# A change to a kernel

A Trainium2 kernel in raw Bass. Each change is traced through the code before it is run; then its result is given, and at the end why.

## The inputs

From the reference program:

~~~python
D_MODEL = 1024
BATCH = 1
SEQ = 256
DEPTH = 2
HEAD_DIM = 64
CHUNK = 64
FOX_HEADS = 4
FOX_BLOCK = 128
GLA_HEADS = 4
GLA_LOWRANK = 16
GLA_TAU = 16.0
RET_HEADS = 4
ROPE_THETA = 10000.0
SSD_HEADS = 8
SSD_GROUPS = 2
SSD_STATE = 64
SSD_CONV = 4
SSD_INNER = SSD_HEADS * HEAD_DIM
SSD_CONV_CH = SSD_INNER + 2 * SSD_GROUPS * SSD_STATE
FOX_W = FOX_HEADS * HEAD_DIM
GLA_W = GLA_HEADS * HEAD_DIM
RET_W = RET_HEADS * HEAD_DIM
N_BRANCH = 4
FFN_HIDDEN = ((8 * D_MODEL + 3 * 256 - 1) // (3 * 256)) * 256
NORM_EPS = 1e-6
IN_SPLITS = (FOX_W, FOX_W, FOX_W, FOX_HEADS,
             GLA_W, GLA_W, GLA_W, GLA_LOWRANK, GLA_W,
             RET_W, RET_W, RET_W, RET_W,
             SSD_INNER, SSD_CONV_CH, SSD_HEADS,
             N_BRANCH * D_MODEL)
N_IN = sum(IN_SPLITS)
N_BRANCHES = 4
BRANCH_WIDTH = D_MODEL // N_BRANCHES
MOBA_HEADS = 4
MOBA_HEAD_DIM = BRANCH_WIDTH // MOBA_HEADS
MOBA_BLOCK = 256
MOBA_TOPK = 3
Q_BLOCK = 128
CONV_WIDTH = 3
DIFF_HEADS = 4
def setup_inputs(seed=0):
    out = dict(first_inputs(seed))
    for name, value in second_inputs(seed + 1).items():
        if name != "x":
            out[name + "_2"] = value
    return out
def setup_inputs(seed=0):
    import zlib
    import numpy as np
    out = dict(_drawn_inputs(seed))
    spreads = {}
    factors = {'fox_qn': 3.825,
     'fox_kn': 5.695,
     'gla_norm': 2.858,
     'ret_norm': 2.851,
     'ssd_conv_b': 3.059,
     'diff_lambda_2': 2.89,
     'ssd_norm': 2.985,
     'diff_subln_g_2': 3.668,
     'pool_scale_2': 2.999,
     'ffn_norm_g_2': 2.861}
    for name, (base, spread) in spreads.items():
        noise = np.random.default_rng([zlib.crc32(name.encode()), seed]).standard_normal(out[name].shape)
        drawn = base * np.exp(spread * noise) if base else spread * noise
        out[name] = jnp.asarray(drawn.astype(out[name].dtype))
    for name, factor in factors.items():
        out[name] = (out[name] * factor).astype(out[name].dtype)
    return out
~~~

## The kernel

This version passes the check below. Parts that the changes do not touch are left out, as marked.

~~~python
import math
from contextlib import ExitStack
import numpy as np
import concourse.bass as bass
from concourse import mybir
F32 = mybir.dt.float32
F32R = mybir.dt.float32r
I32 = mybir.dt.int32
U32 = mybir.dt.uint32
ALU = mybir.AluOpType
ACT = mybir.ActivationFunctionType
AX = mybir.AxisListType.X
P = 128
D = 1024
S = 256
KT = D // P
NT = S // P
L1 = 2
HD = 64
RH = 4
# ... lines 21 to 26 stand in the diff
HI = 3
BIG = 3.0e38
# ... lines 29 to 36 left out
def constants():
    a = np.arange(P)
    j, t = a[:, None], a[None, :]
    parts = [
# ... lines 41 to 49 left out
        ("half", (j // 64 == np.arange(2)[None]) * 1.0),
# ... lines 51 to 56 stand in the diff
    for name, m in parts:
        CST[name] = (at, m.shape[1])
        at += m.shape[1]
    return np.concatenate([m.astype(np.float32) for _, m in parts], 1)
# ... lines 61 to 93 left out
def program(nc, a, out, stop=99):
    ctx = ExitStack()
    with ctx:
# ... lines 97 to 101 left out
        top = [base + (-base) % 64]
        def sb(name, shape, dtype=F32, at=None):
            size = int(np.prod(shape[1:])) * 4
            if at is None:
                at = top[0]
                top[0] += size + (-size) % 32
                assert top[0] <= base + room, (name, top[0] - base, room)
            return nc.alloc_sbuf_tensor_at(name, shape, dtype, offset=at)
        ring_at = top[0]
        raw = sb("raw", [P, RAW, 2048])
        lo = sb("w_lo", [P, RAW, 2048], F32R, at=ring_at)
        hi = sb("w_hi", [P, HI, 2048], F32R)
        xhi = sb("xhi", [P, 10, S], F32R)
        xlo = sb("xlo", [P, 10, S], F32R)
        x = sb("x", [P, NT, D])
        u_at = top[0]
# ... lines 118 to 120 left out
        ghi = sb("ghi", [P, 2, NT, P], F32R, at=u_at)
# ... lines 122 to 127 stand in the diff
        fgain = sb("fgain", [P, D], at=g_at + 16384)
        NC = max(v[0] + v[1] for v in CST.values())
        cst = sb("cst", [P, NC])
        def C(name, lo_=0, n=None):
            at, w = CST[name]
            return cst[:, at + lo_:at + (w if n is None else lo_ + n)]
        cols1 = sb("cols1", [P, L1, 60])
        cols2 = sb("cols2", [P, L1, 25])
# ... lines 136 to 141 left out
        nstat = sb("nstat", [P, 8])
# ... lines 143 to 151 left out
        E = sb("E", [P, 6, 256])
# ... lines 153 to 166 left out
        top[0] = type1_at
        router = sb("router", [P, KT, NE])
        wgrp = sb("wgrp", [64, L1, 4, 64])
        biasT = sb("biasT", [P, 8, S])
# ... lines 171 to 179 stand in the diff
        plT = sb("plT", [64, 4, S], at=u_at + 4 * 2560 + 2048)
        onehot = sb("onehot", [33, 384], at=g_at + 24576)
# ... lines 182 to 193 stand in the diff
        X = [4, 5, 6, 7]
        scratch = nc.dram_tensor("bias_rows", (8, 384), F32, kind="Internal").ap()
        def sem(name):
            return ctx.enter_context(nc.semaphore(name))
        full = [sem(f"bank_full{i}") for i in range(8)]
        free = [sem(f"bank_free{i}") for i in range(8)]
        raw_full = [sem(f"raw_full{i}") for i in range(RAW)]
        hi_ready = sem("hi_ready")
        lo_ready = sem("lo_ready")
        w_used = sem("w_used")
        x_loaded, cst_loaded, par_loaded = sem("x_loaded"), sem("cst_loaded"), sem("par_loaded")
        par2_loaded, rows_out, bias_in, fgain_in, stored = (sem(n) for n in
            ("par2_loaded", "bias_rows_out", "bias_in", "final_gain_in", "stored"))
# ... lines 207 to 213 stand in the diff
                     conv_out=3, conv_exp=3, xbc=3, ssd_c=1, ssd_x=1, cb=1, ssd_p=8, ssd_dx=2, z_exp=1, y_ssd=1,
# ... lines 215 to 217 left out
        T = {name: sem(name) for name in STEPS}
        def at(name, l, n=1):
            return l * STEPS[name] + n
        uses, fulls = [0] * 8, [0] * 8
        USE, FULL, CH, FFB = {}, {}, {}, {}
        def claim(key, *banks, streamed=False):
            for b in banks:
                uses[b] += 1
                USE[key, b] = uses[b]
                if not streamed:
                    fulls[b] += 1
                    FULL[key, b] = fulls[b]
        phases = []
# ... lines 231 to 235 left out
        phases = phases[:2 * stop]
        c = ffb = 0
        XREADY = []
        last_x = None
        for k in phases:
# ... lines 241 to 246 left out
            if k[0] in ("mix1", "mix2"):
# ... lines 248 to 263 left out
                last_x = [(b, USE[(k, "out"), b] + 1) for b in range(4)]
            else:
                J = FFJ[k[0]]
# ... lines 267 to 283 stand in the diff
            return USE[key, b] + 1
        def fl(key, b):
# ... lines 286 to 294 stand in the diff
            dn(0, 0, 4)
            n = (J - 3) // 2
# ... lines 297 to 302 left out
            for j in range(1 + 2 * n, J - 1):
                u0(j + 1, 0, 2 + 3 * j)
# ... lines 305 to 312 stand in the diff
            def slot(c, it=0, eo=0, per=0):
                if c >= RAW:
                    sp.wait_ge(w_used, c - RAW + 1 + 6 * it + per * eo)
                return c % RAW
# ... lines 317 to 332 left out
            def feed_forward(c0, J, wa, wb, wd, eo=0, per=0):
                va, vb = (w.rearrange("(k p) n -> p k n", p=P) for w in (wa, wb))
                def up(j, it, c, k0):
                    s = slot(c0 + c, it, eo, per)
                    dst = raw[:, s, :].rearrange("p (k n) -> p k n", k=4)
                    f = j * FB + it * (2 * FB)
                    sp.dma_start(dst[:, :, 0:FB], va[:, k0:k0 + 4, bass.ds(f, FB)]).then_inc(raw_full[s], 16)
                    sp.dma_start(dst[:, :, FB:2 * FB], vb[:, k0:k0 + 4, bass.ds(f, FB)]).then_inc(raw_full[s], 16)
                def down(j, it, c):
                    s = slot(c0 + c, it, eo, per)
                    for i in range(2):
                        f = j * FB + i * P + it * (2 * FB)
                        sp.dma_start(raw[:, s, 1024 * i:1024 * i + 1024], wd[bass.ds(f, P), :]).then_inc(raw_full[s], 16)
                walk(sp, J, lambda j, it, c: up(j, it, c, 0), lambda j, it: None,
                     lambda j, it, c: up(j, it, c, 4), down)
            for k in phases:
# ... lines 349 to 366 left out
                elif k[0] == "ffn1":
                    feed_forward(c0, FFJ[k[0]], a["w_ffn_in"][l][:, 0:FH1], a["w_ffn_in"][l][:, FH1:2 * FH1], a["w_ffn_out"][l])
                elif k[0] == "ffn2":
# ... lines 370 to 379 stand in the diff
        @block.tensor
        def _(pe):
            mm = nc.tensor.matmul
            ident = C("ident")
            def tr(dst, src):
                return nc.tensor.transpose(dst, src, ident)
            def gemm_half(banks, c, k0, start, stop, it=0, eo=0, per=0):
                s, h = c % RAW, c % HI
                pe.wait_ge(lo_ready, c + 1 + 6 * it + per * eo)
                for k in range(4):
                    for t in range(NT):
                        tok = slice(t * P, t * P + P)
                        wh, wl = (w[:, i, k * 512:k * 512 + 512] for w, i in ((hi, h), (lo, s)))
                        mm(bank[banks[t]][:, :], xhi[:, k0 + k, tok], wh, start=start and k == 0, stop=False)
                        mm(bank[banks[t]][:, :], xlo[:, k0 + k, tok], wh, start=False, stop=False)
                        last = mm(bank[banks[t]][:, :], xhi[:, k0 + k, tok], wl, start=False, stop=stop and k == 3)
                last.then_inc(w_used, 1)
# ... lines 397 to 416 left out
            def norm(k, n):
                pe.wait_ge(norm_h, 2 * n + 2)
                for i in range(4):
                    transposes_to(k, X[i], [hrow[:, t, (2 * i + kk) * P:(2 * i + kk + 1) * P] for kk in range(2) for t in range(NT)])
# ... lines 421 to 634 left out
            def mixer(k):
# ... lines 636 to 692 left out
                for b in range(4):
                    pe.wait_ge(free[b], use((k, "out"), b))
                for i in range(4):
# ... lines 696 to 726 stand in the diff
                if k[0] == "norm":
                    norm(k, n)
# ... lines 729 to 733 left out
                else:
                    b, key = X[0], (k, "router")
                    for i in range(4):
                        pe.wait_ge(free[X[i]], ev(("norm", k[1], "moe"), X[i]))
                    for t in range(NT):
                        for kt in range(KT):
                            for j, xx in enumerate((xhi, xlo)):
# ... lines 741 to 748 stand in the diff
            def link(ins):
                links[0] += 1
                ins.then_inc(act_link, 1)
                act.wait_ge(act_link, links[0])
# ... lines 753 to 759 stand in the diff
                    act.wait_ge(w_used, c - HI + 1 + 6 * it + per * eo)
                go(hi[:, c % HI, :], raw[:, c % RAW, :], ACT.Copy).then_inc(hi_ready, 1)
            def rsqrt(dst, src, n, eps, done):
                link(go(dst, src, ACT.Ln, scale=1.0 / n, bias=eps))
                go(dst, dst, ACT.Exp, scale=-0.5).then_inc(done, 1)
            def norm(k, n, ready):
# ... lines 766 to 773 left out
                for i in range(4):
                    b = X[i]
                    act.wait_ge(full[b], fl(k, b))
                    for j in range(2):
                        kt = 2 * i + j
                        last = go(xhi[:, kt, :], bank[b][:, j * 256:j * 256 + 256], ACT.Copy, scale=gain_col(k, kt))
                    last.then_inc(norm_hi, 1)
# ... lines 781 to 787 stand in the diff
                go(dst[:, P:3 * P], bank[b][:, P:3 * P], ACT.Exp, bias=small[:, 17 + 2 * h:18 + 2 * h],
                   accum_out=small[:, 36 + h:37 + h]).then_inc(free[b], 1)
            def evac(key, b, dst, src, f=ACT.Copy, **kw):
                go(dst, src, f, **kw).then_inc(free[b], 1)
            def gemm_out(k, n):
                first = k[0] == "mix1"
                mixb = 8 if first else 5
                act.wait_ge(w_used, CH[k] + 2 * n + 2)
# ... lines 796 to 802 left out
            def wait_full(key, b):
                act.wait_ge(full[b], fl(key, b))
# ... lines 805 to 947 left out
            def mixer(k):
# ... lines 949 to 957 left out
                for pos in range(2 * nb, 2 * nb + ny):
                    conv(c0 + pos + 2)
                for i in range(4):
# ... lines 961 to 986 stand in the diff
                last = go(rot[:, i], ang[:, i], ACT.Sin)
# ... lines 988 to 994 left out
            for k, ready in zip(phases, XREADY):
# ... lines 996 to 998 left out
                elif k[0] in ("mix1", "mix2"):
                    if k == ("mix2", 0):
                        act.wait_ge(setup2_v, 1)
                        go(lam[:, :, 0:2], lam[:, :, 0:2], ACT.Exp).then_inc(setup_s, 1)
# ... lines 1003 to 1005 left out
                else:
                    act.wait_ge(route_m, 1)
# ... lines 1008 to 1016 stand in the diff
            V = nc.vector
            def link(ins):
                links[0] += 1
# ... lines 1020 to 1026 stand in the diff
                                ALU.subtract).then_inc(lo_ready, 1)
            def lo_tiles(b, hi_sem, hi_val, i, gain):
                dve.wait_ge(hi_sem, hi_val)
                for j in range(2):
                    kt = 2 * i + j
                    src = bank[b][:, j * 256:j * 256 + 256]
# ... lines 1033 to 1036 left out
            def norm(k, n):
                l, f = k[1], k[2]
                dve.wait_ge(norm_rstd, n + 1)
                for t in range(NT):
                    if f is None:
                        if t == 0:
# ... lines 1043 to 1054 stand in the diff
                dve.wait_ge(full[b], fl(key, b))
            def out_of(k, n):
                for t in range(NT):
                    dve.wait_ge(free[gbank(n, t)], ev((k, "gemm", n), gbank(n, t)))
            def maxima(key, b, h, name, l, n):
                wait_full(key, b)
                V.tensor_reduce(small[:, 16 + 2 * h:17 + 2 * h], bank[b][:, 0:P], AX, ALU.max, negate=True)
                V.tensor_reduce(small[:, 17 + 2 * h:18 + 2 * h], bank[b][:, P:3 * P], AX, ALU.max, negate=True).then_inc(T[name], 1)
# ... lines 1063 to 1073 left out
            def two(ap):
                return ap.rearrange("p (t n) -> p t n", t=2)
# ... lines 1076 to 1202 left out
                            last = V.tensor_scalar(kT[:, g, :], E[:, 5, :], C("half", g, 1), None, ALU.mult)
# ... lines 1204 to 1319 left out
            def mixer(k):
# ... lines 1321 to 1332 left out
                for br in range(4):
# ... lines 1334 to 1339 left out
                    for t in range(NT):
                        for n in range(2):
# ... lines 1342 to 1344 left out
                            V.tensor_tensor(dst, bank[b][:, :], gg, ALU.mult).then_inc(free[b], 1)
# ... lines 1346 to 1350 left out
                dve.wait_ge(w_used, c0 + pos)
                for t in range(NT):
                    for n in range(2):
# ... lines 1354 to 1390 stand in the diff
            V.memset(epst[:, 1:2], 1e-5)
# ... lines 1392 to 1422 left out
            for k in phases:
# ... lines 1424 to 1448 left out
                    mixer(k)
# ... lines 1450 to 1479 stand in the diff
            G = nc.gpsimd
            links = [0]
            loads = [0, 0]
            def link(ins):
                links[0] += 1
                ins.then_inc(pool_link, 1)
                pool.wait_ge(pool_link, links[0])
# ... lines 1487 to 1577 left out
            for k, ready in zip(phases, XREADY):
# ... lines 1579 to 1592 left out
                elif k[0] == "mix2":
                    if k[1] == 0:
                        pool.wait_ge(free[X[0]], ev("bias_rows", X[0]))
                        pool.dma_start(scratch, tabT[0:8, :]).then_inc(rows_out, 16)
# ... lines 1597 to 1602 stand in the diff
FFJ = {"ffn1": FH1 // FB, "ffn2": FH1 // FB, "moe": FH2 // FB}
# ... lines 1604 to 1626 left out
~~~

## The check

Each version is built for the chip and then run in the instruction-level simulator with its race detector on. The run must end, and the outputs must be finite and agree with the reference within bounds. A version can fail by a data race, a semaphore race, a deadlock, NaN or inf, wrong values, a read of memory that it has not written, or a refusal by the build. The simulator fills memory that was never written with NaN and refuses most reads of bytes that still belong to an earlier tile.

## Change 1, to the kernel above

~~~diff
--- before.py
+++ after.py
@@ -21,6 +21,8 @@
 FH1 = 2816
 FH2 = 3584
 NE = 8
+MORE = (2 * S) // (P + 1)
+JOBS = NE + MORE + 1
 FB = 256
 BLK = 512
 RAW = 6
@@ -51,6 +53,8 @@
         ("halfs", (j // 64 == np.arange(2)[None]) * 0.125),
         ("quarter", (j // 32 == np.arange(4)[None]) * 32 ** -0.5),
         ("experts", np.zeros((P, 1)) + np.arange(NE)[None]),
+        ("countdown", np.zeros((P, 1)) + NE - np.arange(NE)[None]),
+        ("slots", np.zeros((P, 1)) + np.arange(P)[None]),
         ("freq", np.zeros((P, 1)) + (np.float32(10000.0) ** (-np.arange(32, dtype=np.float32) / np.float32(32)))[None]),
     ]
     at = 0
@@ -122,6 +126,10 @@
         glo = sb("glo", [P, 2, NT, P], F32R, at=u_at + 2048)
         silu = sb("silu", [P, NT, FB], at=u_at + 4096)
         gprod = sb("gprod", [P, NT, FB], at=u_at + 6144)
+        pick = sb("pick", [P, NT, P], at=u_at + 8192)
+        pick_g = sb("pick_g", [P, NT, P], at=u_at + 9216)
+        pick_t = sb("pick_t", [P, NT, P], at=u_at + 10240)
+        y = sb("y", [P, D], at=u_at + 11264)
         hrow = sb("hrow", [P, NT, D], at=g_at)
         rope_t = sb("rope_t", [P, 3, NT, 8, 32], at=g_at + 8192)
         sq = sb("sq", [P, NT, 512], at=g_at + 16384)
@@ -171,9 +179,11 @@
         poolw = sb("poolw", [P, 4, 384])
         tab = sb("tab", [33, 8])
         tabT = sb("tabT", [8, 384])
+        p2_at = top[0]
         P2m = sb("P2m", [P, 4, 384])
         kT2 = sb("kT2", [P, 2, S])
         qM2 = sb("qM2", [P, 4, 2, S])
+        mgain = sb("mgain", [P, D], at=p2_at)
         type2_end = top[0]
         top[0] = max(type1_end, type2_end)
         ybT = sb("ybT", [P, 2, S], at=u_at + 4 * 2560)
@@ -182,12 +192,20 @@
         ang = sb("ang", [P, 4, NT, 32], at=g_at + 24576)
         posi = sb("posi", [P, NT], I32, at=g_at + 28672)
         posf = sb("posf", [P, NT], at=g_at + 28672 + 64)
-        gate8 = sb("gate8", [P, NT, 8])
-        m8 = sb("m8", [P, NT, 8])
-        i8 = sb("i8", [P, NT, 8], U32)
-        i8f = sb("i8f", [P, NT, 2])
-        lg8 = sb("lg8", [P, NT, 8])
-        top2 = sb("top2", [P, NT, 4])
+        gate8 = sb("gate8", [P, NT, 8], at=u_at + 15360)
+        m8 = sb("m8", [P, NT, 8], at=u_at + 15424)
+        i8 = sb("i8", [P, NT, 8], U32, at=u_at + 15488)
+        i8f = sb("i8f", [P, NT, 2], at=u_at + 15552)
+        lg8 = sb("lg8", [P, NT, 8], at=u_at + 15568)
+        top2 = sb("top2", [P, NT, 4], at=u_at + 15632)
+        chosen = sb("chosen", [P, NT, 8], at=u_at + 15664)
+        rank = sb("rank", [P, 3, 8], at=u_at + 15728)
+        over = sb("over", [P, 4, 8], at=u_at + 15824)
+        prod8 = sb("prod8", [P, NT, 8], at=u_at + 15952)
+        jobpos = sb("jobpos", [P, NT, JOBS], at=u_at + 16016)
+        jobgate = sb("jobgate", [P, NT, JOBS], at=u_at + 16112)
+        jobs_f = sb("jobs_f", [P, 4], at=u_at + 16208)
+        jobs_i = sb("jobs_i", [P, 4], I32, at=u_at + 16224)
         if top[0] > base + room:
             raise ValueError("SBUF")
         bank = [ctx.enter_context(nc.psum_tensor(f"bank{i}", [P, 512], F32)) for i in range(8)]
@@ -207,7 +225,11 @@
         setup_v, setup_s, setup2_v = sem("setup_vector"), sem("setup_scalar"), sem("setup2_vector")
         norm_ss, norm_rstd, norm_h, norm_hi = sem("norm_sumsq"), sem("norm_rstd"), sem("norm_rows"), sem("norm_hi")
         silu_done, ghi_done = sem("silu_done"), sem("gated_hi")
-        route_m, route_e, routed = sem("route_max"), sem("route_exp"), sem("routed")
+        route_m, route_e = sem("route_max"), sem("route_exp")
+        chosen_ready, routed = sem("chosen_ready"), sem("routed")
+        pick_ready = sem("pick_ready")
+        gather_hi = sem("gather_hi")
+        moe_gain_in = sem("moe_gain_in")
         dve_link, act_link, pool_link = sem("vector_link"), sem("scalar_link"), sem("pool_link")
         STEPS = dict(z_abs=1, z_log=1, decay=1, fox_ss=1, fox_rstd=1, fox_qn=1, builds=12, fox_max=4,
                      gla_prod=1, gla_p=4, gate_exp=2, br_ss=3, br_rstd=3, y_gla=1, y_ret=1, rope=1, ret_decay=4,
@@ -267,17 +289,30 @@
                 FFB[k] = ffb
                 if k[0] == "moe":
                     claim((k, "router"), X[0])
-                for e in range(NE if k[0] == "moe" else 1):
+                    claim((k, "rank"), X[1])
+                    claim((k, "gather"), 2, 3)
+                    u0, f0 = list(uses), list(fulls)
+                    for j in range(J):
+                        claim((k, "U", j), j % 2, streamed=True)
+                        if j == 0:
+                            claim((k, "scatter"), X[2], X[3], 2, 3)
+                            claim((k, "turned"), X[2])
+                        if j == J - 1:
+                            claim((k, "next"), 2, 3)
+                        claim((k, "T", j), j % 2)
+                    claim((k, "D"), X[0], X[1], streamed=True)
+                    JU, JF = [m - n for m, n in zip(uses, u0)], [m - n for m, n in zip(fulls, f0)]
+                    c += 2
+                else:
                     for j in range(J):
                         for t in range(NT):
-                            claim((k, e, "U", j), 2 * (j % 2) + t, streamed=True)
-                            claim((k, e, "T", j), 2 * (j % 2) + t)
-                    claim((k, e, "D"), *X, streamed=True)
+                            claim((k, "U", j), 2 * (j % 2) + t, streamed=True)
+                            claim((k, "T", j), 2 * (j % 2) + t)
+                    claim((k, "D"), *X, streamed=True)
                     c += 3 * J
                     ffb += 2 * J
-                last_x = [(b, USE[(k, e, "D"), b] + 1) for b in X]
+                    last_x = [(b, USE[(k, "D"), b] + 1) for b in X]
         END = c
-        MOE0 = CH.get(("moe", 1), END)
         def use(key, b):
             return USE[key, b]
         def ev(key, b):
@@ -286,9 +321,10 @@
             return FULL[key, b]
         def gbank(n, t):
             return 2 * (n % 2) + t
-        def walk(eng, J, u0, tr, u1, dn):
+        def walk(eng, J, u0, tr, u1, dn, early=lambda: None, late=lambda: None):
             u0(0, 0, 0)
             u1(0, 0, 1)
+            early()
             u0(1, 0, 2)
             tr(0, 0)
             u1(1, 0, 3)
@@ -305,8 +341,17 @@
                 tr(j, 0)
                 u1(j + 1, 0, 3 + 3 * j)
                 dn(j, 0, 4 + 3 * j)
+            late()
             tr(J - 1, 0)
             dn(J - 1, 0, 3 * J - 1)
+        def each_job(eng, job):
+            with eng.Fori(0, NE) as e:
+                job(e)
+            nj = eng.value_load(jobs_i[0:1, MORE:MORE + 1], min_val=NE, max_val=NE + MORE)
+            with eng.If(nj > NE):
+                with eng.Fori(NE, nj) as e:
+                    job(e)
+            return nj
         block = ctx.enter_context(nc.Block())
         @block.sync
         def _(sp):
@@ -370,10 +415,20 @@
                     feed_forward(c0, FFJ[k[0]], a["dense_w1_2"][0], a["dense_w3_2"][0], a["dense_w2_2"][0])
                 else:
                     J = FFJ[k[0]]
+                    wts = [a["moe_w1_2"][0], a["moe_w3_2"][0], a["moe_w2_2"][0]]
+                    def job(e, expert):
+                        feed_forward(c0, J, *(w[bass.ds(expert, 1)].rearrange("a k n -> (a k) n") for w in wts), e, 3 * J)
                     with sp.Fori(0, NE) as e:
-                        feed_forward(c0, J, a["moe_w1_2"][0][bass.ds(e, 1)].rearrange("a k n -> (a k) n"),
-                                     a["moe_w3_2"][0][bass.ds(e, 1)].rearrange("a k n -> (a k) n"),
-                                     a["moe_w2_2"][0][bass.ds(e, 1)].rearrange("a k n -> (a k) n"), e, 3 * J)
+                        job(e, e)
+                    sp.wait_ge(routed, 1)
+                    nj = sp.value_load(jobs_i[0:1, MORE:MORE + 1], min_val=NE, max_val=NE + MORE)
+                    with sp.If(nj > NE):
+                        with sp.Fori(NE, nj) as e:
+                            job(e, sp.value_load(jobs_i[0:1, bass.ds(e - NE, 1)], min_val=0, max_val=NE - 1))
+                    for i in range(2):
+                        s = slot(c0 + i, 0, nj, 3 * J)
+                        for h in range(2):
+                            sp.dma_start(raw[0:1, s, 8 * h:8 * h + 8], a["ones8"]).then_inc(raw_full[s], 16)
             sp.wait_ge(norm_h, 2 * len([k for k in phases if k[0] == "norm"]) + 2)
             sp.dma_start(out.rearrange("(t p) n -> p t n", p=P), hrow[:, :, :]).then_inc(stored, 16)
             sp.wait_ge(stored, 16)
@@ -696,31 +751,92 @@
                     pe.wait_ge(free[X[i]], ev((k, "mT", i), X[i]))
                     gemm_rows((0, 1, 2, 3), c, xt(2 * i), i == 0, i == 3)
                     c += 1
-            def feed_forward(k, J, eo=0):
-                c0, per = CH[k], 3 * J
+            def feed_forward(k, J):
+                c0 = CH[k]
                 for i in range(4):
                     pe.wait_ge(free[X[i]], ev(("norm", k[1], k[0]), X[i]))
                 def up(j, it, c, half):
                     banks = [gbank(j, t) for t in range(NT)]
                     if half == 0:
                         for b in banks:
-                            pe.wait_ge(free[b], use((k, 0, "U", j), b) + 2 * it + J * eo)
-                    gemm_half(banks, c0 + c, 4 * half, half == 0, half == 1, it, eo, per)
+                            pe.wait_ge(free[b], use((k, "U", j), b) + 2 * it)
+                    gemm_half(banks, c0 + c, 4 * half, half == 0, half == 1, it)
                 def turn(j, it):
                     for t in range(NT):
                         b = gbank(j, t)
-                        pe.wait_ge(free[b], use((k, 0, "T", j), b) + 2 * it + J * eo)
+                        pe.wait_ge(free[b], use((k, "T", j), b) + 2 * it)
                         tr(bank[b][:, 0:P], gprod[:, t, 0:P])
                         tr(bank[b][:, P:2 * P], gprod[:, t, P:2 * P]).then_inc(full[b], 1)
                 def down(j, it, c):
                     if j == 0:
                         for b in X:
-                            pe.wait_ge(free[b], use((k, 0, "D"), b) + eo)
+                            pe.wait_ge(free[b], use((k, "D"), b))
                     for t in range(NT):
                         b = gbank(j, t)
-                        pe.wait_ge(free[b], ev((k, 0, "T", j), b) + 2 * it + J * eo)
-                    gemm_rows(X, c0 + c, lambda kk, t: (ghi[:, kk, t, :], glo[:, kk, t, :]), j == 0, j == J - 1, it, eo, per)
+                        pe.wait_ge(free[b], ev((k, "T", j), b) + 2 * it)
+                    gemm_rows(X, c0 + c, lambda kk, t: (ghi[:, kk, t, :], glo[:, kk, t, :]), j == 0, j == J - 1, it)
                 walk(pe, J, lambda j, it, c: up(j, it, c, 0), turn, lambda j, it, c: up(j, it, c, 1), down)
+            def gather(k, e):
+                pe.wait_ge(pick_ready, e + 1)
+                for i in range(2):
+                    b = 2 + i
+                    pe.wait_ge(free[b], use((k, "gather"), b) + JU[b] * e)
+                    for m in range(4):
+                        for t in range(NT):
+                            last = mm(bank[b][:, m * P:m * P + P], hrow[:, t, (4 * i + m) * P:(4 * i + m + 1) * P],
+                                      pick[:, t, :], start=t == 0, stop=t == NT - 1)
+                    last.then_inc(full[b], 1)
+            def scatter(k, e):
+                for b in (X[0], X[1]):
+                    pe.wait_ge(free[b], use((k, "D"), b) + JU[b] * e)
+                for b, (t, n) in zip((X[2], X[3], 2, 3), ((0, 0), (0, 1), (1, 0), (1, 1))):
+                    pe.wait_ge(free[b], use((k, "scatter"), b) + JU[b] * e)
+                    mm(bank[b][:, :], pick_t[:, t, :], y[:, n * 512:n * 512 + 512], start=True, stop=True).then_inc(full[b], 1)
+            def expert_job(k, J, e):
+                c0, per = CH[k], 3 * J
+                def up(j, it, c, half):
+                    b = j % 2
+                    if half == 0:
+                        pe.wait_ge(free[b], use((k, "U", j), b) + 2 * it + JU[b] * e)
+                    if j == 0:
+                        pe.wait_ge(free[2 + half], ev((k, "gather"), 2 + half) + JU[2 + half] * e)
+                    s, h = (c0 + c) % RAW, (c0 + c) % HI
+                    pe.wait_ge(lo_ready, c0 + c + 1 + 6 * it + per * e)
+                    for m in range(4):
+                        kt, w = 4 * half + m, slice(m * 512, m * 512 + 512)
+                        mm(bank[b][:, :], xhi[:, kt, 0:P], hi[:, h, w], start=kt == 0, stop=False)
+                        mm(bank[b][:, :], xlo[:, kt, 0:P], hi[:, h, w], start=False, stop=False)
+                        last = mm(bank[b][:, :], xhi[:, kt, 0:P], lo[:, s, w], start=False, stop=kt == KT - 1)
+                    last.then_inc(w_used, 1)
+                def early():
+                    scatter(k, e)
+                    b = X[2]
+                    pe.wait_ge(free[b], use((k, "turned"), b) + JU[b] * e)
+                    for t in range(NT):
+                        last = tr(bank[b][:, t * P:t * P + P], pick_g[:, t, :])
+                    last.then_inc(full[b], 1)
+                def turn(j, it):
+                    b = j % 2
+                    pe.wait_ge(free[b], use((k, "T", j), b) + 2 * it + JU[b] * e)
+                    tr(bank[b][:, 0:P], gprod[:, 0, 0:P])
+                    tr(bank[b][:, P:2 * P], gprod[:, 0, P:2 * P]).then_inc(full[b], 1)
+                def down(j, it, c):
+                    if j == 0:
+                        for b in (X[0], X[1]):
+                            pe.wait_ge(free[b], use((k, "D"), b) + JU[b] * e)
+                    pe.wait_ge(free[j % 2], ev((k, "T", j), j % 2) + 2 * it + JU[j % 2] * e)
+                    s, h = (c0 + c) % RAW, (c0 + c) % HI
+                    pe.wait_ge(lo_ready, c0 + c + 1 + 6 * it + per * e)
+                    for m in range(2):
+                        for n in range(2):
+                            o, first, final = bank[X[n]][:, :], j == 0 and m == 0, j == J - 1 and m == 1
+                            w = slice(m * 1024 + n * 512, m * 1024 + n * 512 + 512)
+                            mm(o, ghi[:, m, 0, :], hi[:, h, w], start=first, stop=False)
+                            mm(o, glo[:, m, 0, :], hi[:, h, w], start=False, stop=False)
+                            last = mm(o, ghi[:, m, 0, :], lo[:, s, w], start=False, stop=final)
+                    last.then_inc(w_used, 1)
+                walk(pe, J, lambda j, it, c: up(j, it, c, 0), turn, lambda j, it, c: up(j, it, c, 1), down,
+                     early, lambda: gather(k, e + 1))
             pe.wait_ge(cst_loaded, 16)
             n = 0
             for k in phases:
@@ -741,8 +857,18 @@
                                 last = mm(bank[b][:, t * 8:t * 8 + 8], xx[:, kt, t * P:t * P + P].bitcast(F32), router[:, kt, :],
                                           start=kt == 0 and j == 0, stop=kt == KT - 1 and j == 1)
                     last.then_inc(full[b], 1)
-                    with pe.Fori(0, NE) as e:
-                        feed_forward(k, FFJ["moe"], e)
+                    b = X[1]
+                    pe.wait_ge(free[b], use((k, "rank"), b))
+                    pe.wait_ge(chosen_ready, 1)
+                    mm(bank[b][:, 0:8], C("triu"), chosen[:, 0, :], start=True, stop=True)
+                    for o, m in ((8, "triu"), (16, "ones")):
+                        mm(bank[b][:, o:o + 8], C("ones"), chosen[:, 0, :], start=True, stop=False)
+                        last = mm(bank[b][:, o:o + 8], C(m), chosen[:, 1, :], start=False, stop=True)
+                    last.then_inc(full[b], 1)
+                    gather(k, 0)
+                    pe.wait_ge(routed, 1)
+                    nj = each_job(pe, lambda e: expert_job(k, FFJ["moe"], e))
+                    scatter(k, nj)
         @block.scalar
         def _(act):
             links = [0]
@@ -753,7 +879,7 @@
             def go(dst, src, f, **kw):
                 return nc.scalar.activation(dst, src, f, **kw)
             def conv(c, it=0, eo=0, per=0):
-                if c >= END or (c >= MOE0 and not per):
+                if c >= END and not per:
                     return
                 act.wait_ge(raw_full[c % RAW], 32 * (c // RAW + 1) + 32 * it + 32 * (per // RAW) * eo)
                 if c >= HI:
@@ -781,7 +907,7 @@
             def gain_col(k, kt):
                 l, f = k[1], k[2]
                 return cols1[:, l, kt:kt + 1] if f == "mix1" else cols1[:, l, 8 + kt:9 + kt] if f == "ffn1" \
-                    else cols2[:, l, kt:kt + 1] if f == "mix2" else cols2[:, l, 8 + kt:9 + kt]
+                    else cols2[:, l, kt:kt + 1] if f == "mix2" else cols2[:, l, 8 + kt:9 + kt] if f == "ffn2" else 1.0
             def softmax_exp(key, b, h, dst, max_sem, max_val):
                 act.wait_ge(max_sem, max_val)
                 go(dst[:, 0:P], bank[b][:, 0:P], ACT.Exp, bias=small[:, 16 + 2 * h:17 + 2 * h], accum_out=small[:, 32 + h:33 + h])
@@ -961,26 +1087,39 @@
                     hi_tiles(k, "mT", i, "m_hi" if first else "m_hi_b", l, None)
                 for pos in range(2 * nb + ny, 2 * nb + ny + 4):
                     conv(c0 + pos + 2)
-            def feed_forward(k, J, eo=0):
-                c0, per, f0 = CH[k], 3 * J, FFB[k]
+            def feed_forward(k, J):
+                c0 = CH[k]
                 def up_done(j, it, c):
-                    conv_in_expert(c, it)
+                    conv(c0 + c + 2, it)
+                    for t in range(NT):
+                        act.wait_ge(w_used, c0 + c + 1 + 6 * it)
+                        go(silu[:, t, :], bank[gbank(j, t)][:, 0:FB], ACT.Silu).then_inc(silu_done, 1)
+                def turn(j, it):
                     for t in range(NT):
                         b = gbank(j, t)
-                        act.wait_ge(w_used, c0 + c + 1 + 6 * it + per * eo)
-                        go(silu[:, t, :], bank[b][:, 0:FB], ACT.Silu).then_inc(silu_done, 1)
-                def conv_in_expert(c, it):
-                    if k[0] != "moe" or c + 2 < per:
-                        conv(c0 + c + 2, it, eo, per)
+                        act.wait_ge(full[b], fl((k, "T", j), b) + it)
+                        go(ghi[:, :, t, :], bank[b][:, 0:FB].rearrange("p (a b) -> p a b", a=2), ACT.Copy).then_inc(ghi_done, 1)
+                walk(act, J, lambda j, it, c: conv(c0 + c + 2, it), turn, up_done, lambda j, it, c: conv(c0 + c + 2, it))
+            def gathered(k, e):
+                for i in range(2):
+                    b = 2 + i
+                    act.wait_ge(full[b], fl((k, "gather"), b) + JF[b] * e)
+                    go(xhi[:, 4 * i:4 * i + 4, 0:P], bank[b][:, :].rearrange("p (m n) -> p m n", m=4), ACT.Copy).then_inc(gather_hi, 1)
+            def expert_job(k, J, e):
+                c0, per = CH[k], 3 * J
+                def up_done(j, it, c):
+                    conv(c0 + c + 2, it, e, per)
+                    act.wait_ge(w_used, c0 + c + 1 + 6 * it + per * e)
+                    go(silu[:, 0, :], bank[j % 2][:, 0:FB], ACT.Silu).then_inc(silu_done, 1)
                 def turn(j, it):
-                    for t in range(NT):
-                        b = gbank(j, t)
-                        act.wait_ge(full[b], fl((k, 0, "T", j), b) + it + (J // 2) * eo)
-                        go(ghi[:, :, t, :], bank[b][:, 0:FB].rearrange("p (a b) -> p a b", a=2), ACT.Copy).then_inc(ghi_done, 1)
-                if k[0] == "moe":
-                    conv(c0, 0, eo, per)
-                    conv(c0 + 1, 0, eo, per)
-                walk(act, J, lambda j, it, c: conv_in_expert(c, it), turn, up_done, lambda j, it, c: conv_in_expert(c, it))
+                    b = j % 2
+                    act.wait_ge(full[b], fl((k, "T", j), b) + it + JF[b] * e)
+                    go(ghi[:, :, 0, :], bank[b][:, 0:FB].rearrange("p (a b) -> p a b", a=2), ACT.Copy).then_inc(ghi_done, 1)
+                walk(act, J, lambda j, it, c: conv(c0 + c + 2, it, e, per), turn, up_done,
+                     lambda j, it, c: conv(c0 + c + 2, it, e, per), late=lambda: gathered(k, e + 1))
+                act.wait_ge(w_used, c0 + per + per * e)
+                for n in range(2):
+                    go(y[:, n * 512:n * 512 + 512], bank[X[n]][:, :], ACT.Copy).then_inc(free[X[n]], 1)
             eps1, eps2 = epst[:, 0:1], epst[:, 1:2]
             act.wait_ge(setup_v, 1)
             for i in range(2):
@@ -1008,9 +1147,12 @@
                     for t in range(NT):
                         last = go(top2[:, t, 0:1], m8[:, t, 1:2], ACT.Exp, bias=top2[:, t, 1:2])
                     last.then_inc(route_e, 1)
-                    with act.Fori(0, NE) as e:
-                        feed_forward(k, FFJ["moe"], e)
-            norm(("norm", 0, None), n, last_x)
+                    gathered(k, 0)
+                    act.wait_ge(routed, 1)
+                    nj = each_job(act, lambda e: expert_job(k, FFJ["moe"], e))
+                    for b in (X[2], X[3], 2, 3):
+                        act.wait_ge(free[b], ev((k, "scatter"), b) + JU[b] * nj)
+            norm(("norm", 0, None), n, None if phases[-1][0] == "moe" else last_x)
         @block.vector
         def _(dve):
             links = [0]
@@ -1020,7 +1162,7 @@
                 ins.then_inc(dve_link, 1)
                 dve.wait_ge(dve_link, links[0])
             def conv(c, it=0, eo=0, per=0):
-                if c >= END or (c >= MOE0 and not per):
+                if c >= END and not per:
                     return
                 dve.wait_ge(hi_ready, c + 1 + 6 * it + per * eo)
                 V.tensor_tensor(lo[:, c % RAW, :], raw[:, c % RAW, :], hi[:, c % HI, :].bitcast(F32),
@@ -1043,12 +1185,18 @@
                             dve.wait_ge(fgain_in, 16)
                         V.scalar_tensor_tensor(out=hrow[:, t, :], in0=x[:, t, :], scalar=nstat[:, 4 + t:5 + t], in1=fgain[:, :],
                                                op0=ALU.mult, op1=ALU.mult).then_inc(norm_h, 1)
+                    elif f == "moe":
+                        if t == 0:
+                            dve.wait_ge(moe_gain_in, 16)
+                        V.scalar_tensor_tensor(out=hrow[:, t, :], in0=x[:, t, :], scalar=nstat[:, 4 + t:5 + t], in1=mgain[:, :],
+                                               op0=ALU.mult, op1=ALU.mult).then_inc(norm_h, 1)
                     else:
                         V.tensor_scalar(hrow[:, t, :], x[:, t, :], nstat[:, 4 + t:5 + t], None, ALU.mult).then_inc(norm_h, 1)
                 if f is None:
                     return
                 col = (lambda kt: cols1[:, l, kt:kt + 1]) if f == "mix1" else (lambda kt: cols1[:, l, 8 + kt:9 + kt]) if f == "ffn1" \
-                    else (lambda kt: cols2[:, l, kt:kt + 1]) if f == "mix2" else (lambda kt: cols2[:, l, 8 + kt:9 + kt])
+                    else (lambda kt: cols2[:, l, kt:kt + 1]) if f == "mix2" else (lambda kt: cols2[:, l, 8 + kt:9 + kt]) \
+                    if f == "ffn2" else (lambda kt: 1.0)
                 for i in range(4):
                     lo_tiles(X[i], norm_hi, 4 * n + i + 1, i, col)
             def wait_full(key, b):
@@ -1354,37 +1502,121 @@
                         b = 2 * t + n
                         xx = x[:, t, n * 512:n * 512 + 512]
                         V.tensor_tensor(xx, bank[b][:, :], xx, ALU.add).then_inc(free[b], 1)
-            def feed_forward(k, J, eo=0):
-                c0, per, f0 = CH[k], 3 * J, FFB[k]
-                def cv(c, it):
-                    if k[0] != "moe" or c + 2 < per:
-                        conv(c0 + c + 2, it, eo, per)
+            def feed_forward(k, J):
+                c0, f0 = CH[k], FFB[k]
                 def up_done(j, it, c):
-                    cv(c, it)
+                    conv(c0 + c + 2, it)
                     for t in range(NT):
                         b = gbank(j, t)
-                        dve.wait_ge(silu_done, f0 + 2 * j + t + 1 + 4 * it + 2 * J * eo)
+                        dve.wait_ge(silu_done, f0 + 2 * j + t + 1 + 4 * it)
                         V.tensor_tensor(gprod[:, t, :], bank[b][:, FB:2 * FB], silu[:, t, :], ALU.mult).then_inc(free[b], 1)
                 def turn(j, it):
                     for t in range(NT):
                         b = gbank(j, t)
-                        dve.wait_ge(ghi_done, f0 + 2 * j + t + 1 + 4 * it + 2 * J * eo)
+                        dve.wait_ge(ghi_done, f0 + 2 * j + t + 1 + 4 * it)
                         V.tensor_tensor(glo[:, :, t, :], bank[b][:, 0:FB].rearrange("p (a b) -> p a b", a=2),
                                         ghi[:, :, t, :].bitcast(F32), ALU.subtract).then_inc(free[b], 1)
-                if k[0] == "moe":
-                    conv(c0, 0, eo, per)
-                    conv(c0 + 1, 0, eo, per)
-                walk(dve, J, lambda j, it, c: cv(c, it), turn, up_done, lambda j, it, c: cv(c, it))
-                dve.wait_ge(w_used, c0 + per + per * eo)
+                walk(dve, J, lambda j, it, c: conv(c0 + c + 2, it), turn, up_done, lambda j, it, c: conv(c0 + c + 2, it))
+                dve.wait_ge(w_used, c0 + 3 * J)
                 for t in range(NT):
                     for n in range(2):
                         b = X[2 * t + n]
                         xx = x[:, t, n * 512:n * 512 + 512]
-                        if k[0] == "moe":
-                            V.scalar_tensor_tensor(out=xx, in0=bank[b][:, :], scalar=gate8[:, t, bass.ds(eo, 1)], in1=xx,
-                                                   op0=ALU.mult, op1=ALU.add).then_inc(free[b], 1)
-                        else:
-                            V.tensor_tensor(xx, bank[b][:, :], xx, ALU.add).then_inc(free[b], 1)
+                        V.tensor_tensor(xx, bank[b][:, :], xx, ALU.add).then_inc(free[b], 1)
+            def pick_tokens(e):
+                for t in range(NT):
+                    where = jobpos[:, t, bass.ds(e, 1)]
+                    V.tensor_scalar(pick[:, t, :], C("slots"), where, None, ALU.is_equal)
+                    last = V.tensor_scalar(pick_g[:, t, :], C("slots"), where, jobgate[:, t, bass.ds(e, 1)], ALU.is_equal, ALU.mult)
+                last.then_inc(pick_ready, 1)
+            def gathered(k, e):
+                for i in range(2):
+                    b, rows = 2 + i, slice(4 * i, 4 * i + 4)
+                    dve.wait_ge(gather_hi, 2 * e + i + 1)
+                    V.tensor_tensor(xlo[:, rows, 0:P], bank[b][:, :].rearrange("p (m n) -> p m n", m=4),
+                                    xhi[:, rows, 0:P].bitcast(F32), ALU.subtract).then_inc(free[b], 1)
+            def scattered(k, e):
+                for b, (t, n) in zip((X[2], X[3], 2, 3), ((0, 0), (0, 1), (1, 0), (1, 1))):
+                    xx = x[:, t, n * 512:n * 512 + 512]
+                    dve.wait_ge(full[b], fl((k, "scatter"), b) + JF[b] * e)
+                    V.tensor_tensor(xx, bank[b][:, :], xx, ALU.add).then_inc(free[b], 1)
+            def expert_job(k, J, e):
+                c0, per, f0 = CH[k], 3 * J, FFB[k]
+                def up_done(j, it, c):
+                    conv(c0 + c + 2, it, e, per)
+                    dve.wait_ge(silu_done, f0 + j + 1 + 2 * it + J * e)
+                    V.tensor_tensor(gprod[:, 0, :], bank[j % 2][:, FB:2 * FB], silu[:, 0, :], ALU.mult).then_inc(free[j % 2], 1)
+                def turn(j, it):
+                    dve.wait_ge(ghi_done, f0 + j + 1 + 2 * it + J * e)
+                    V.tensor_tensor(glo[:, :, 0, :], bank[j % 2][:, 0:FB].rearrange("p (a b) -> p a b", a=2),
+                                    ghi[:, :, 0, :].bitcast(F32), ALU.subtract).then_inc(free[j % 2], 1)
+                def early():
+                    scattered(k, e)
+                    b = X[2]
+                    dve.wait_ge(full[b], fl((k, "turned"), b) + JF[b] * e)
+                    V.tensor_copy(pick_t[:, :, :].rearrange("p t n -> p (t n)"), bank[b][:, 0:NT * P]).then_inc(free[b], 1)
+                    pick_tokens(e + 1)
+                walk(dve, J, lambda j, it, c: conv(c0 + c + 2, it, e, per), turn, up_done,
+                     lambda j, it, c: conv(c0 + c + 2, it, e, per), early, lambda: gathered(k, e + 1))
+            def route(k):
+                b, key = X[0], (k, "router")
+                V.memset(pick_t[:, :, :], 0.0)
+                V.memset(y[:, :], 0.0)
+                V.memset(jobpos[:, :, :], -1.0)
+                V.memset(jobgate[:, :, :], 0.0)
+                wait_full(key, b)
+                V.tensor_copy(lg8[:, :, :], two(bank[b][:, 0:16])).then_inc(free[b], 1)
+                dve.wait_ge(free[b], ev(key, b))
+                for t in range(NT):
+                    last = V.max(m8[:, t, :], lg8[:, t, :])
+                link(last)
+                for t in range(NT):
+                    V.max_index(i8[:, t, :], m8[:, t, :], lg8[:, t, :])
+                    last = V.tensor_scalar(top2[:, t, 1:2], m8[:, t, 0:1], -1.0, None, ALU.mult)
+                last.then_inc(route_m, 1)
+                dve.wait_ge(route_m, 1)
+                link(V.tensor_copy(i8f[:, :, :], i8[:, :, 0:2]))
+                for t in range(NT):
+                    last = V.tensor_scalar(chosen[:, t, :], C("experts"), i8f[:, t, 0:1], None, ALU.is_equal)
+                link(last)
+                for t in range(NT):
+                    last = V.scalar_tensor_tensor(out=chosen[:, t, :], in0=C("experts"), scalar=i8f[:, t, 1:2], in1=chosen[:, t, :],
+                                                  op0=ALU.is_equal, op1=ALU.add)
+                last.then_inc(chosen_ready, 1)
+                dve.wait_ge(route_e, 1)
+                link(V.tensor_scalar_add(top2[:, :, 2:3], top2[:, :, 0:1], 1.0))
+                link(V.reciprocal(top2[:, :, 2:3], top2[:, :, 2:3]))
+                link(V.tensor_tensor(top2[:, :, 3:4], top2[:, :, 2:3], top2[:, :, 0:1], ALU.mult))
+                for t in range(NT):
+                    V.tensor_scalar(gate8[:, t, :], C("experts"), i8f[:, t, 0:1], top2[:, t, 2:3], ALU.is_equal, ALU.mult)
+                    last = V.tensor_scalar(lg8[:, t, :], C("experts"), i8f[:, t, 1:2], top2[:, t, 3:4], ALU.is_equal, ALU.mult)
+                link(last)
+                V.tensor_tensor(jobgate[:, :, 0:NE], gate8[:, :, :], lg8[:, :, :], ALU.add)
+                b, key = X[1], (k, "rank")
+                wait_full(key, b)
+                V.tensor_copy(rank[:, :, :].rearrange("p t n -> p (t n)"), bank[b][:, 0:24]).then_inc(free[b], 1)
+                dve.wait_ge(free[b], ev(key, b))
+                link(V.scalar_tensor_tensor(out=rank[:, 0:NT, :], in0=chosen[:, :, :], scalar=1e6, in1=rank[:, 0:NT, :],
+                                            op0=ALU.mult, op1=ALU.add))
+                link(V.tensor_scalar(jobpos[:, :, 0:NE], rank[:, 0:NT, :], 1000001.0, None, ALU.subtract))
+                pick_tokens(0)
+                link(V.tensor_scalar(over[:, 0, :], rank[:, 2, :], float(P), None, ALU.is_gt))
+                V.tensor_reduce(jobs_f[:, MORE:MORE + 1], over[:, 0, :], AX, ALU.add)
+                link(V.tensor_tensor(over[:, 1, :], over[:, 0, :], C("countdown"), ALU.mult))
+                link(V.max(over[:, 2, :], over[:, 1, :]))
+                for i in range(MORE):
+                    link(V.tensor_scalar(over[:, 3, :], over[:, 1, :], over[:, 2, i:i + 1], None, ALU.is_equal))
+                    for src, dst in ((jobpos, jobpos), (jobgate, jobgate)):
+                        for t in range(NT):
+                            last = V.tensor_tensor(prod8[:, t, :], src[:, t, 0:NE], over[:, 3, :], ALU.mult)
+                        link(last)
+                        link(V.tensor_reduce(dst[:, :, NE + i:NE + i + 1], prod8[:, :, :], AX, ALU.add))
+                V.tensor_scalar(jobpos[:, :, NE:NE + MORE], jobpos[:, :, NE:NE + MORE], float(P), None, ALU.subtract)
+                link(V.tensor_scalar(jobs_f[:, 0:MORE], over[:, 2, 0:MORE], -1.0, float(NE), ALU.mult, ALU.add))
+                link(V.tensor_scalar(jobs_f[:, 0:MORE], jobs_f[:, 0:MORE], float(NE - 1), None, ALU.min))
+                link(V.tensor_scalar_add(jobs_f[:, MORE:MORE + 1], jobs_f[:, MORE:MORE + 1], float(NE)))
+                V.tensor_copy(jobs_i[:, :], jobs_f[:, :]).then_inc(routed, 1)
+                dve.wait_ge(routed, 1)
             for b in range(8):
                 V.memset(small[:, 56 + b:57 + b], 0.0).then_inc(free[b], 1)
             V.memset(epst[:, 0:1], 1e-6)
@@ -1450,30 +1682,10 @@
                 elif k[0] != "moe":
                     feed_forward(k, FFJ[k[0]])
                 else:
-                    b, key = X[0], (k, "router")
-                    wait_full(key, b)
-                    V.tensor_copy(lg8[:, :, :], bank[b][:, 0:16].rearrange("p (t n) -> p t n", t=2)).then_inc(free[b], 1)
-                    dve.wait_ge(free[b], ev(key, b))
-                    for t in range(NT):
-                        last = V.max(m8[:, t, :], lg8[:, t, :])
-                    link(last)
-                    for t in range(NT):
-                        V.max_index(i8[:, t, :], m8[:, t, :], lg8[:, t, :])
-                        last = V.tensor_scalar(top2[:, t, 1:2], m8[:, t, 0:1], -1.0, None, ALU.mult)
-                    last.then_inc(route_m, 1)
-                    dve.wait_ge(route_m, 1)
-                    link(V.tensor_copy(i8f[:, :, :], i8[:, :, 0:2]))
-                    dve.wait_ge(route_e, 1)
-                    link(V.tensor_scalar_add(top2[:, :, 2:3], top2[:, :, 0:1], 1.0))
-                    link(V.reciprocal(top2[:, :, 2:3], top2[:, :, 2:3]))
-                    link(V.tensor_tensor(top2[:, :, 3:4], top2[:, :, 2:3], top2[:, :, 0:1], ALU.mult))
-                    for t in range(NT):
-                        V.tensor_scalar(gate8[:, t, :], C("experts"), i8f[:, t, 0:1], top2[:, t, 2:3], ALU.is_equal, ALU.mult)
-                        last = V.tensor_scalar(lg8[:, t, :], C("experts"), i8f[:, t, 1:2], top2[:, t, 3:4], ALU.is_equal, ALU.mult)
-                    link(last)
-                    link(V.tensor_tensor(gate8[:, :, :], gate8[:, :, :], lg8[:, :, :], ALU.add))
-                    with dve.Fori(0, NE) as e:
-                        feed_forward(k, FFJ["moe"], e)
+                    route(k)
+                    gathered(k, 0)
+                    nj = each_job(dve, lambda e: expert_job(k, FFJ["moe"], e))
+                    scattered(k, nj)
             norm(("norm", 0, None), n)
         @block.gpsimd
         def _(pool):
@@ -1597,6 +1809,9 @@
                         pool.wait_ge(rows_out, 16)
                         pool.dma_start(biasT[:, :, :], bass.AP(scratch.tensor, 0, [[1, P], [384, 8], [1, S]])).then_inc(bias_in, 16)
                     merge(k)
+                    if k[1] == L1 - 1 and ("moe", k[1]) in phases:
+                        pool.wait_ge(full[X[2]], fl((k, "dy1"), X[2]))
+                        pool.dma_start(mgain[:, :], a["ffn_norm_g_2"][k[1]].partition_broadcast(P)).then_inc(moe_gain_in, 16)
             for b, v in last_x:
                 pool.wait_ge(free[b], v)
             pool.dma_start(fgain[:, :], a["final_norm_g_2"].partition_broadcast(P)).then_inc(fgain_in, 16)
~~~

### Trace

**Step 1, the hunks in order.**
- MORE = 512 // 129 = 3 and JOBS = 12. Constants gain `countdown` (8 columns) and `slots` (128).
- pick, pick_g, pick_t and y go into the u area; mgain lies over P2m; the router buffers move to u_at+15360 and up.
- New semaphores: chosen_ready, pick_ready, gather_hi, moe_gain_in.
- Claims for moe are redone with JU and JF; `walk` gains early and late; `each_job` is new.
- SP loads 8 fixed jobs, then nj−8 more, then two dummy chunks.
- PE gets gather, scatter, expert_job and the rank matmuls. ACT gets gathered and expert_job. DVE gets route, pick_tokens, gathered, scattered and expert_job.
- The moe norm scales rows by mgain; Pool loads mgain.

**Step 2, bytes in the u area.** pick ends at 9216, pick_g at 10240, pick_t at 11264, y at 15360. gate8, m8 and i8 take 64 each, to 15552; i8f to 15568, lg8 15632, top2 15664, chosen 15728, rank 15824, over 15952, prod8 16016, jobpos 16112, jobgate 16208, jobs_f 16224, jobs_i 16240. No two overlap. ghi, glo, silu and gprod end at 8192. plT already reaches u_at+16384, so the area holds this. plT and ybT are mix2 buffers, and the memsets in `route` follow the moe norm. cst grows by 544 bytes and about 320 leave the stack; the total cannot be formed from the print.

**Step 3, claims.** J = 14. JU: banks 0 and 1 are 14 each, banks 2 and 3 are 2, X[2] is 2, X[3], X[0] and X[1] are 1. JF: 7, 7, 2, 2, X[2] 2, X[3] 1, X[0] and X[1] 0. Does gather for e+1 wait at the right value? Let gather's USE on bank 2 be G. Scatter is G+1, `next` is G+2, and `use(gather)+JU*(e+1)` is G+2 at e = 0. It agrees. At e = 7 scatter waits G+15, after gathers 0 to 7 and scatters 0 to 6. The same holds for full.

**Step 4, the weight ring.** per = 42 divides by both 6 and 3. END = c0+2, so the preceding phase converts c0 and c0+1 with per 0; a job converts c+2 from c = 0 to 41, that is chunks 2 to 43, the last two being the next job's first. For the last job, what fills them? SP's dummies: two DMAs of 16 on each slot give the 32 that `conv` awaits. `slot(c0 + i, 0, nj, 3 * J)` waits w_used c0+i−5+42·nj, reached before the job's end. The unfilled bytes hold old finite lo data, and no matmul reads the result. Their last DVE write reaches ACT through lo_ready, w_used and raw_full, so the order is kept. No cycle: ACT's conv of c+2 needs only chunks through c−1 used.

**Step 5, one middle j on banks.** For U j, PE writes bank j%2 after free; ACT waits w_used, writes silu; DVE waits silu_done f0+j+1+2·it+14·e, writes gprod, frees. PE's turn waits that free. May ACT overwrite silu early? The up j+1 second half follows turn j on PE, and turn j waited for gprod j. ghi is rewritten after full of turn j, which follows down j−1 on PE; the TensorE page says matmuls complete in order. At the loop it adds 2 uses and 1 full, as claimed.

**Step 6, route arithmetic.** chosen is linked between its two writes, then chosen_ready. rank columns 0 to 8 are triu·chosen0, 8 to 16 ones·chosen0 + triu·chosen1, 16 to 24 the totals. Whether triu includes the diagonal stands in left-out lines; its name reads as inclusive, which gives 1-based ranks. rank + 1e6 − 1000001 is rank−1 for chosen tokens and negative otherwise, exact in fp32. Three starts in one bank clear bits, but each earlier group is finished, so nothing is lost.

**Step 7, overflow.** Three experts with 129 fit in 512, four do not, so MORE suffices. The largest countdown is the lowest index; its jobpos less 128 fills column 8+i. Where the maximum is 0, over[:,3] marks all experts not overfull and the column is junk; is it used? Job nj is only gathered into xhi and xlo; scatter nj uses job nj−1's pick_t and y. Finite and harmless. pick_tokens reaches at most index 11, written by memset. jobs_f has all four columns written before jobs_i is copied. Each prod8 read is behind a link.

**Step 8, pick and pick_t.** DVE `early` waits all four scatter fulls, then turned, then copies pick_t, then overwrites pick and pick_g. PE's gather e and transposes of pick_g precede that full. pick_ready is e+1 after pick_tokens(e), matching `pick_ready, e + 1`. pick_g transposed is [slot, token], the lhsT that scatter needs. Job 0 scatters zero memory, memset before routed.

**Step 9, xhi, y, hrow.** gathered(e+1) rewrites xhi after gather's full, and gather follows every up of job e on PE. up j = 0 waits free[2+half] at ev(gather). ACT writes y after w_used c0+42+42·e; the earlier scatter is before that on PE. scatter waits free of X[0] and X[1], which ACT raises after y. Final norm: ACT waits all four scatter evacuations at nj, so x is complete and hrow's last gather is done. `None` as ready also was the first phase's last_x, so that path exists.

**Step 10, mgain and fgain.** mgain's 4096 bytes sit inside P2m's 6144. Pool waits full of dy1 on X[2]; whether every P2m reader precedes it is in left-out lines, though merge comes first on Pool. DVE waits moe_gain_in 16. fgain now loads after mix2's out; it shares sq's bytes. Was sq a norm buffer? The earlier code loaded fgain on the very event that started the final norm, so printed lines point to sq as mixer-only.

**Step 11, legality.** Vector adds take one PSUM input each. Gather and scatter are fp32 on both operands; up and down are F32R on both. V.max has 8 inputs. Pointer scalars are both fp32. ones8 and the register-addressed value_load rest on unprinted parts; the Trainium skill does not say.

**Step 12, weighing.** No ordering hole or count mismatch was found. The riskiest new access is the mgain DMA over P2m, closed as far as printed by `pool.wait_ge(full[X[2]], fl((k, "dy1"), X[2]))`; next are the dummy chunks, closed by the raw_full count of 32. The forecast is that it should pass, with leftover doubt for a race on mgain or a builder refusal.

Verdict before the run: it passes the check (chance of passing: 77 in 100).

### Result

The version was refused by the build.

~~~text
AssertionError: SBUF tensor lg8_119 offset=134480 not aligned to 32
  line 1839, in kernel: program(nc, a, out)
  line 199, in program: lg8 = sb("lg8", [P, NT, 8], at=u_at + 15568)
  line 113, in sb: return nc.alloc_sbuf_tensor_at(name, shape, dtype, offset=at)
~~~

## Trying a fix

The message refuses `lg8` because offset 134480 is no multiple of 32. With `at=u_at + 15568` this makes `u_at` 118912, which is 3716 times 32, so the fault lies in the addend: 15568 leaves 16. The change placed `i8f` at 15552 with 64 bytes less than its neighbours, only 2 * 2 * 4 = 16, and packed `lg8` right behind it. `sb` rounds sizes up to 32 on the stack, but a given `at` goes unrounded to the allocator. The same slip carries on: `top2`, `chosen`, `rank`, `over`, `prod8`, `jobpos`, `jobgate` and `jobs_f` all leave 16. This repair pads the 16-byte buffers `i8f` and `jobs_f` to 32: eight later starts and `lg8` move by 16, `jobs_i` by 32. Keeping the order leaves every use untouched.

~~~diff
--- before.py
+++ after.py
@@ -197,14 +197,14 @@
         i8 = sb("i8", [P, NT, 8], U32, at=u_at + 15488)
         i8f = sb("i8f", [P, NT, 2], at=u_at + 15552)
-        lg8 = sb("lg8", [P, NT, 8], at=u_at + 15568)
-        top2 = sb("top2", [P, NT, 4], at=u_at + 15632)
-        chosen = sb("chosen", [P, NT, 8], at=u_at + 15664)
-        rank = sb("rank", [P, 3, 8], at=u_at + 15728)
-        over = sb("over", [P, 4, 8], at=u_at + 15824)
-        prod8 = sb("prod8", [P, NT, 8], at=u_at + 15952)
-        jobpos = sb("jobpos", [P, NT, JOBS], at=u_at + 16016)
-        jobgate = sb("jobgate", [P, NT, JOBS], at=u_at + 16112)
-        jobs_f = sb("jobs_f", [P, 4], at=u_at + 16208)
-        jobs_i = sb("jobs_i", [P, 4], I32, at=u_at + 16224)
+        lg8 = sb("lg8", [P, NT, 8], at=u_at + 15584)
+        top2 = sb("top2", [P, NT, 4], at=u_at + 15648)
+        chosen = sb("chosen", [P, NT, 8], at=u_at + 15680)
+        rank = sb("rank", [P, 3, 8], at=u_at + 15744)
+        over = sb("over", [P, 4, 8], at=u_at + 15840)
+        prod8 = sb("prod8", [P, NT, 8], at=u_at + 15968)
+        jobpos = sb("jobpos", [P, NT, JOBS], at=u_at + 16032)
+        jobgate = sb("jobgate", [P, NT, JOBS], at=u_at + 16128)
+        jobs_f = sb("jobs_f", [P, 4], at=u_at + 16224)
+        jobs_i = sb("jobs_i", [P, 4], I32, at=u_at + 16256)
         if top[0] > base + room:
             raise ValueError("SBUF")
~~~

Every placed start is now a multiple of 32, and none overlaps: `jobgate` ends at 16224, `jobs_f` at 16240, `jobs_i` at 16272. That stays below 16384, where `plT` already ends, so no new bytes are reached and the stack total is unchanged. The refusal came before any instruction was built, so it may hide a second fault: the `mgain` load over `P2m`, the register loads or the dummy chunks. The counts traced agree, so a pass is the likelier end. Chance of passing: 76 in 100.

The patched version read memory that it had not written, or went out of bounds.

~~~text
RuntimeError: Attempt to read data for sbuf tensor raw_49 (id: 7) accessed memory that's potentially conflicting with
  - w_lo_50 (line 113, 
~~~

### A second try, on top of the first

The first fault is gone: the build accepts the kernel, and the run now shows another that the refusal hid. The message, cut after `w_lo_50 (line 113,`, names a read of `raw` over bytes that belong to `w_lo`; both lie at `ring_at`. The trace saw these bytes in step 4 and wrongly took finite leftovers as readable. A slot holds `lo` data once converted. The change's closing loads put only `raw[0:1, s, 8 * h:8 * h + 8]` back: 16 of 2048 columns in one partition. Yet in the last job `conv(c0 + c + 2, it, e, per)` at c = 40 and 41 reads the whole of `raw[:, c % RAW, :]`, on ACT and then DVE. Each closing load therefore has to fill its 1024-column half on all 128 partitions, as `down` does. Skipping the conversion in the body shared by all jobs would break their counts.

~~~diff
--- before.py
+++ after.py
@@ -429,5 +429,5 @@
                         s = slot(c0 + i, 0, nj, 3 * J)
                         for h in range(2):
-                            sp.dma_start(raw[0:1, s, 8 * h:8 * h + 8], a["ones8"]).then_inc(raw_full[s], 16)
+                            sp.dma_start(raw[:, s, 1024 * h:1024 * h + 1024], wts[2][0][0:P, :]).then_inc(raw_full[s], 16)
             sp.wait_ge(norm_h, 2 * len([k for k in phases if k[0] == "norm"]) + 2)
             sp.dma_start(out.rearrange("(t p) n -> p t n", p=P), hrow[:, :, :]).then_inc(stored, 16)
~~~

Two halves of 1024 columns cover all 2048 on every partition, so both conversions read only bytes just loaded. The source is 128 rows of the first expert's `moe_w2_2`, which is finite and the same width. Each slot still receives two increments of 16, and `slot` still waits for `w_used` before the larger write, so no count changes. No matmul reads the result. What remains is the message's cut end and code after the jobs, perhaps not yet simulated. Chance of passing: 80 in 100.

The patched version passed the check.

The run confirms both repairs together under the check; the patched version was not run on a chip. Full closing loads cure the second fault for the check: both conversions read bytes loaded for them. The message is cut before it names the reading instruction; that the closing conversions are the read was taken from the code, and the passing run bears it out. This repair only satisfies the check's rule on tiles: without it the conversions would read old finite values whose result nothing uses, so the outputs would be the same. Counts, waits and the change's design stay; only more data is loaded. The first try's "64 bytes less than its neighbours" is false: `i8f` takes 16 bytes against `i8`'s 64, which is 48 less. No other printed place needs mending.

## Why change 1 failed

Two rules decide the case. The first comes from the build's message: an SBUF tensor placed with `alloc_sbuf_tensor_at`, called as `sb` calls it here, must start at a multiple of 32. The Trainium skill's SBUF page asks only element alignment of an operand, a different and looser rule. Before the change `gate8` to `top2` had no `at`, so the rounding in `sb` protected them.

The second comes from the check: most reads of bytes that still belong to an earlier tile are refused, and two tensors over the same bytes count as two tiles even where one stands in for the other on purpose. A slot of the weight ring passes from `raw` to `w_lo` at each conversion, so a load has to take back all that the next conversion reads. Before the change each pass of the loop over experts stopped converting at its own last chunk, by `c + 2 < per`, and so needed no closing chunks.

On a chip. The build refuses this version, so no program exists and nothing reaches a chip.

The trace in hindsight. Step 2 stopped short; its sums are right. It wrote "i8f to 15568, lg8 15632" and tested the new addresses for overlap, never for alignment. The line `top[0] += size + (-size) % 32` pointed to the granularity, and an explicit `at` visibly bypasses it. Step 11, on legality, looked at operands and matmul dtypes and not at the placements.

Step 4 found the second place and dismissed it: "The unfilled bytes hold old finite lo data, and no matmul reads the result." That speaks of values. The check also asks which tile the bytes belong to, and the text of the check says so. Step 12 called the dummy chunks closed by the raw_full count of 32, but a count shows that loads have landed, not how much of the slot they cover.

Step 12's riskiest item, the `mgain` load, did not fail: the patched version passes with it unchanged.

To carry over. When a change moves SBUF tensors from a rounding stack allocator to hand-written offsets, take each new offset modulo the builder's 32 bytes as well as checking overlap, above all after a tensor whose size is not a multiple of 32. When it adds filler loads to a ring shared by two tiles, compare the bytes loaded with the bytes read, even where the result is unused.
